# A change to a kernel

A Trainium2 kernel in raw Bass. Each change is traced through the code before it is run; then its result is given, and at the end why.

## The inputs

From the reference program:

~~~python
D_MODEL = 1024
BATCH = 1
SEQ = 1024
DEPTH = 2
GRID_W = 64
CTX_LEN = 256
CONV_WIDTH = 3
D_CONV = 512
N_DIFF_HEADS = 4
DIFF_QK_DIM = 64
DIFF_V_DIM = 128
D_ATTN = N_DIFF_HEADS * DIFF_V_DIM
N_FOURIER_GROUPS = 8
FOURIER_GROUP = D_MODEL // N_FOURIER_GROUPS
D_FF = 4 * D_MODEL
Q_BLOCK = 128
ROPE_BASE = 10000.0
LN_EPS = 1e-6
SUBLN_EPS = 1e-5
DEEPNORM_ALPHA = (2.0 * DEPTH) ** 0.25
DEEPNORM_BETA = (8.0 * DEPTH) ** -0.25
N_EVEN = (DEPTH + 1) // 2
N_ODD = DEPTH // 2
COL_CONV = 3 * D_CONV
COL_Q = N_DIFF_HEADS * 2 * DIFF_QK_DIM
COL_K = N_DIFF_HEADS * 2 * DIFF_QK_DIM
COL_V = D_ATTN
Q0 = COL_CONV
K0 = Q0 + COL_Q
V0 = K0 + COL_K
D_IN = V0 + COL_V
DEPTH_2 = 1
N_META = 16
D_MIX = D_MODEL
D_POOL = D_MIX // 4
POOL_WINDOWS = (2, 4, 8, 16)
POOL_GROUPS = len(POOL_WINDOWS)
POOL_GW = D_POOL // POOL_GROUPS
D_CONV_2 = D_MIX // 4
CONV_K = 31
D_RNN = D_MIX - D_POOL - D_CONV_2
RG_HEADS = 8
RG_HD = D_RNN // RG_HEADS
RG_CONV_K = 4
RG_C = 8.0
D_FF_2 = 4 * D_MODEL
def setup_inputs(seed=0):
    out = dict(first_inputs(seed))
    for name, value in second_inputs(seed + 1).items():
        if name != "x":
            out[name + "_2"] = value
    return out
def setup_inputs(seed=0):
    import zlib
    import numpy as np
    out = dict(_drawn_inputs(seed))
    spreads = {}
    factors = {'ctx': 4.651,
     'ada_b': 4.2,
     'lambda_qk': 8.0,
     'subln_g': 8.0,
     'convb_dw_b_2': 6.079,
     'convb_ln_g_2': 3.813,
     'convb_ln_b_2': 8.0,
     'rg_b_a_2': 31.682,
     'rg_b_x_2': 8.0,
     'pool_scale_2': 3.05}
    for name, (base, spread) in spreads.items():
        noise = np.random.default_rng([zlib.crc32(name.encode()), seed]).standard_normal(out[name].shape)
        drawn = base * np.exp(spread * noise) if base else spread * noise
        out[name] = __import__('jax').numpy.asarray(drawn.astype(out[name].dtype))
    for name, factor in factors.items():
        out[name] = (out[name] * factor).astype(out[name].dtype)
    return out
~~~

## The kernel

This version passes the check below. Parts that the changes do not touch are left out, as marked.

~~~python
import math
from contextlib import ExitStack
import numpy as np
import concourse.bass as bass
from concourse import mybir
P = 128
F32 = mybir.dt.float32
F32R = mybir.dt.float32r
ALU = mybir.AluOpType
ACT = mybir.ActivationFunctionType
AX_X = mybir.AxisListType.X
T = 1024
D = 1024
TT = T // P
KT = D // P
CH = 512
NCH = T // CH
TPC = CH // P
CTX = 256
CTT = CTX // P
D_FF = 4096
# ... lines 22 to 31 left out
META = 16
# ... lines 33 to 38 left out
N_PAGE = 13
# ... lines 40 to 43 left out
PAIRS = D_FF // (2 * P)
# ... lines 45 to 47 left out
STEPS_OF = 4
# ... lines 49 to 54 left out
    start, at, groups = {}, 0, []
# ... lines 56 to 67 left out
        self.sem, self.step, self.of = sem, step, of
        self.count, self.value = 0, {}
    def inc(self, *key):
        self.count += self.step
        if key and key in self.value and self.value[key] != self.count:
            raise ValueError(f"{self.sem} {key} is signalled twice or in another order")
        self.value[key] = self.count
        return self.sem, self.step
    def also(self, *key):
        self.value[key] = self.count
    def at(self, *key):
        if key not in self.value and not self.of.counting:
            raise KeyError(f"{self.sem} {key}")
        return self.sem, self.value.get(key, 0)
    def now(self):
        return self.sem, self.count
# ... lines 84 to 86 left out
    def wait_ge(self, sem, value):
        if value > self.seen.get(id(sem), 0):
            self.seen[id(sem)] = value
            self.engine.wait_ge(sem, value)
# ... lines 91 to 96 left out
    def take(self, on, key, *free, slot=None):
        if slot is None:
            slot = self.n % self.size
            self.n = slot + 1
        for signal, of in self.free[slot]:
            on.wait_ge(*signal.at(*of))
        self.free[slot] = free
        self.where[key] = slot
        return slot
    def of(self, *key):
        return self.where.get(key, 0)
# ... lines 108 to 113 left out
    def __init__(self, pieces, after=None, gate=None, zero=False, size=UNIT, ada=None, att=None,
                 two_phase=None):
        self.pieces, self.after, self.gate, self.zero = pieces, after, gate, zero
        self.size, self.ada, self.att, self.two_phase = size, ada, att, two_phase
        self.spot, self.before, self.left_by = None, [], ()
class Kernel:
# ... lines 120 to 131 left out
    def flag(self, name, step=1):
# ... lines 133 to 137 left out
    def place(self, name, at, shape, dtype=F32):
        return self.nc.alloc_sbuf_tensor_at(name, shape, dtype, offset=self.base + at)
    def allocate(self):
        self.base = (self.nc.sbuf_base + 31) // 32 * 32
        self.col_at, self.col_groups, n_cols = vector_columns()
        at = 0
# ... lines 144 to 155 left out
        self.eps = sb("eps", [P, 3])
        self.small = sb("small", [P, N_SMALL, 16])
# ... lines 158 to 167 left out
        raw_at = at
# ... lines 169 to 172 left out
        u_at = at
# ... lines 174 to 176 left out
        self.H = sb("H", [P, TT, D])
# ... lines 178 to 184 left out
        KB = 1024
        place = self.place
        self.page = place("page", raw_at, [P, N_PAGE, 2, CH])
        self.page_r = place("page_r", raw_at, [P, N_PAGE, 2, CH], F32R)
        self.act_page = place("act_page", r_at, [P, 2 * FB, 2, CH])
# ... lines 190 to 192 left out
        self.ada_land = place("ada_land", self.temp_at + 6 * KB, [P, UNIT])
# ... lines 194 to 238 left out
        assert xc_at + 24 * TM + 32 <= r_at + 44 * KB and self.base + at <= self.nc.sbuf_usable_end, (at, xc_at - r_at)
        half = [P, HALF_K, CH]
        self.pair_raw = [place(f"pair_raw{i}", r_at + (16 + 8 * i) * KB, [P, KT, 2, P]) for i in range(2)]
        self.stash = {(0, 0): place("stash00", r_at + 16 * KB, half), (0, 1): place("stash01", r_at + 24 * KB, half),
                      (1, 0): place("stash10", raw_at + 12 * KB, half), (1, 1): place("stash11", m_at, half)}
        self.row_sum = {"5": place("row_sum5", h_at, [P, 2, HALF_K, CH], F32R),
                        "6": place("row_sum6", h_at + 16 * KB, [P, 2, HALF_K, CH], F32R),
# ... lines 246 to 251 stand in the diff
        self.d_q = dram("d_q", (HEADS, P, T))
        self.d_k = dram("d_k", (HEADS, P, T))
# ... lines 254 to 257 left out
        self.d_h = {name: dram(f"d_h_{name}", (TT, P, D)) for name in TWO_PHASE}
        self.d_act = {name: dram(f"d_act_{name}", (len(PRODUCTS), PAIRS, P, CH)) for name in TWO_PHASE}
        self.banks, self.act_temp, self.stages, self.smalls = Ring(8), Ring(3), Ring(4), Ring(N_SMALL)
# ... lines 261 to 263 left out
        self.up_done, self.down_done = s("up_done"), s("down_done")
        self.gate_turned, self.pe_done, self.ada_taken = s("gate_turned"), s("pe_done"), s("ada_taken")
        self.cc_ok, self.rooted, self.hat_ok = s("cc_ok"), s("rooted"), s("hat_ok")
# ... lines 267 to 269 left out
        self.act_done, self.normed = s("act_done"), s("normed")
        self.ada_row_ok = s("ada_row_ok")
        self.consts_ok, self.cols_ok, self.lam_ok = s("consts_ok"), s("cols_ok"), s("lam_ok")
        self.step, self.measured, self.scaled = s("dve_step"), s("measured"), s("scaled")
        self.ada_x_ok, self.mod_ok, self.lo, self.gated_ok = s("ada_x_ok"), s("mod_ok"), s("lo"), s("gated_ok")
        self.h_added, self.gate_spread = s("h_added"), s("gate_spread")
# ... lines 276 to 289 left out
        self.lambda_in, self.cos_in, self.sin_in, self.conv_read = d("lambda_in"), d("cos_in"), d("sin_in"), d("conv_read")
        self.out_store = [d(f"out_store{i}") for i in range(9)]
# ... lines 292 to 297 stand in the diff
        self.gelu_out, self.gelu_back = [d(f"gelu_out{i}") for i in range(3)], [d(f"gelu_back{i}") for i in range(4)]
    def columns(self, name, i=0, n=1):
        at = self.col_at[name] + i
# ... lines 301 to 305 left out
    def plan_units(self):
        a = self.a
        units = []
        def up(w, col):
            v = w[:, col:col + P].rearrange("(k p) m -> p k m", p=P)
            units.append(Unit([(lambda r: r[:].rearrange("p (k m) -> p k m", k=KT), v)]))
        def down(w, row, gate=None):
# ... lines 313 to 353 left out
        def queries(h):
            for half in range(2):
                units.append(Unit(twice(self.d_q, h, 0, half * CH, CH, 0) + twice(self.d_q, h, 1, half * CH, CH, CH),
                                  after=both("q", h), att=("q", h, half)))
        for h in range(HEADS):
# ... lines 359 to 363 left out
            units.append(Unit(twice(self.d_kc, h, 0, 0, CTX, 0) + twice(self.d_kc, h, 1, 0, CTX, CTX) +
                              [(lambda r, h=h: self.V[h % 2][:, T:KEYS].rearrange("p (k n) -> p k n", k=CTT),
                                v[:, TT:TT + CTT, :])],
                              after=[("kc", h), ("v", TT), ("v", TT + 1)], att=("x", h, 0)))
            units.append(Unit([(lambda r: r[:, 0:T].rearrange("p (k n) -> p k n", k=TT), v[:, 0:TT, :])],
                              after=[("v", t) for t in range(TT)], att=("v", h, 0)))
# ... lines 370 to 406 left out
        order, blk_first = {}, {}
# ... lines 408 to 423 left out
        self.first, at = {}, 0
# ... lines 425 to 433 left out
    def place_units(self):
        conv, mix, fout, in2 = (self.first[name] for name in ("conv", "mix", "fout", "in2"))
        slots = dict(zip(range(mix, mix + 8), (0, 1, 2, 3, 4, 0, 1, 2)))
# ... lines 437 to 439 left out
        left = [[] for _ in range(N_PAGE)]
        ring = 0
        for u in self.units:
            if u.two_phase:
                name = u.two_phase[0]
                for page, step in zip((9, 10, 11, 12, 0, 1, 2, 3), (3, 3, 2, 2, 1, 1, 0, 0)):
# ... lines 446 to 452 stand in the diff
                self.place_mlp_unit(u, left)
# ... lines 454 to 518 left out
        u.before = [("product", (name, blk - 1), "6")] if blk and (what, j) == ("u", 1) else left[hi] + (left[lo] if early else [])
        left[hi] = left[lo] = [("done", u.s)]
# ... lines 521 to 523 left out
        u.hi, u.lo = (self.page_r[:, page].rearrange("p a n -> p (a n)") for page in (hi, lo))
# ... lines 525 to 538 left out
    def wait_left(self, on, ends):
        for kind, *of in ends:
            if kind == "done":
                on.wait_ge(*self.free_slot(*of))
            elif kind == "weight":
# ... lines 544 to 551 stand in the diff
                on.wait_ge(*(self.ada_taken if of[0].ada[:2] in ((0, 1), (0, 0)) else self.ada_x_ok).at(*of[0].ada))
            else:
                on.wait_ge(*(self.att_lo.at("w", of[0].s) if of[0].att else self.low_done(of[0].s)))
    def product_done(self, stage, p):
        return self.down_done.at(stage, p, TPC - 1)
def sync_program(k, sp):
    on = Waits(sp)
    a, at = k.a, 0
    for g, used in enumerate(k.col_groups):
        sp.dma_start(k.temp[g][0:used, 0:P], a["vectors"][at:at + used, :]).then_inc(*k.vec_in[g].inc())
        at += used
    for u in k.units:
# ... lines 564 to 571 left out
        for dst, src in u.pieces:
            sp.dma_start(dst(u.raw), src).then_inc(*k.landing(u).inc())
# ... lines 574 to 580 left out
def act_hi(k, act, on, hi, src, *key):
    return act.copy(hi, src).then_inc(*k.hi.inc(*key))
def dve_lo(k, dve, on, lo, src, hi, *key):
    on.wait_ge(*k.hi.at(*key))
    return dve.tensor_tensor(lo, src, hi.bitcast(F32), ALU.subtract).then_inc(*k.lo.inc(*key))
# ... lines 586 to 607 left out
    before = {4: 0, 5: 1, 6: 4, 7: 6}
# ... lines 609 to 640 left out
def dve_mod(k, dve, on, layer, part, conds=1):
# ... lines 642 to 644 left out
    bias = k.columns("ada_b", 48 * layer + KT * part, KT)
# ... lines 646 to 651 left out
    banks = [k.banks.take(on, ("gate", layer, which, i), (k.gate_ok, (layer, which))) for i in range(2)]
# ... lines 653 to 703 left out
def act_root(k, act, on, rows, *key):
    s = k.small[0:rows, k.smalls.of(*key), :]
    on.wait_ge(*k.measured.at(*key))
    act.activation(s[:, 14:15], s[:, 13:14], ACT.Sqrt, bias=k.eps[0:rows, 0:1]).then_inc(*k.rooted.inc(*key))
# ... lines 708 to 727 left out
        banks = [k.banks.take(on, ("ada row", part, half), (k.ada_row_ok, (part, half))) for half in range(2)]
# ... lines 729 to 761 left out
def act_start(k, act, on):
# ... lines 763 to 768 left out
    def hat(t):
        src, dst, _ = token_tile(k, t)
        act_root(k, act, on, P, "x", t)
        scale, bias = scale_bias(k, P, False, "x", t)
        on.wait_ge(*k.scaled.at("x", t))
        act.activation(dst, src, ACT.Identity, bias=bias, scale=scale).then_inc(*k.hat_ok.inc("x", t))
        load(t + 3)
# ... lines 776 to 787 left out
def dve_start(k, dve, on):
# ... lines 789 to 792 left out
    at = 0
# ... lines 794 to 808 left out
    def hat(t):
        src, _, landed = token_tile(k, t)
        on.wait_ge(*landed.at("in"))
        dve_measure(k, dve, on, src, P, D, False, "x", t)
        dve_scale(k, dve, on, P, False, "x", t)
# ... lines 814 to 827 left out
def pe_turn_chunk(k, pe, on, stage, c, src, ready, groups=range(KT), slots=(None,)):
# ... lines 829 to 848 left out
def dve_turn_chunk(k, dve, on, stage, c, between=None):
# ... lines 850 to 955 left out
def act_project(k, act, on):
    on.wait_ge(*k.mod_ok.at(0, 0))
    scale, shift = (lambda i: k.mod[:, 0, 8 + i:9 + i]), (lambda i: k.mod[:, 0, i:i + 1])
    nothing = lambda: None
    def context():
        on.wait_ge(*k.turned.at("ctx", KT // 2 - 1))
        for j in range(KT):
            t = k.act_temp.take(on, ("ctx", j), (k.lo, ("uc", j)))
            v = k.temp[t]
            act.activation(v[:, 0:CTX], k.bank("ctx", j // 2)[:, (j % 2) * CTX:(j % 2 + 1) * CTX], ACT.Identity,
                           bias=k.mod_ctx[:, j:j + 1], scale=k.mod_ctx[:, 8 + j:9 + j]).then_inc(*k.taken.inc("ctx", j))
# ... lines 967 to 1162 left out
    for part, (first, n) in enumerate(SCORE_PARTS):
# ... lines 1164 to 1169 left out
    (first, n), b = T_PARTS[part], T_BANKS[part]
# ... lines 1171 to 1220 left out
    k.banks.n = 6
# ... lines 1222 to 1257 left out
def act_attention(k, act, on):
# ... lines 1259 to 1265 left out
        first, n = T_PARTS[part]
        act_hi(k, act, on, k.PT[i % 2][:, first:first + n, :].rearrange("p k n -> p (k n)"),
               k.psum[:, T_BANKS[part], 0:n * P], "PT", i, part)
    def exponential(i, c):
# ... lines 1270 to 1279 left out
        act.activation(dst[:], score_columns(k, c), ACT.Exp, bias=sm[:, c:c + 1],
                       accum_out=sm[:, 2 + c:3 + c]).then_inc(*k.exp_done.inc(c, i))
    for i in range(len(STEPS) + 4):
# ... lines 1283 to 1302 left out
        if i >= 4:
# ... lines 1304 to 1306 left out
            act.activation(k.temp[3][:, 0:P], k.O[qt // TPC][:, qt % TPC, h * P:(h + 1) * P], ACT.Square,
                           accum_out=k.sumsq[:, qt, h:h + 1]).then_inc(*k.act_done.inc("sumsq", i - 4))
# ... lines 1309 to 1312 left out
    dve.tensor_tensor(k.stage[n][:], k.bank("up", "project", ("conv", CONV_LAST), c), k.cv[1][:, c * CH:(c + 1) * CH],
                      ALU.mult).then_inc(*k.dve_done.inc("conv", CONV_LAST, c))
# ... lines 1315 to 1388 left out
def pe_down_tile(k, pe, on, stage, tt, units, operands, ready, slots=(None, None)):
    banks = [k.banks.take(on, ("down", stage, tt, half), (k.h_added, (stage, tt, half)), slot=slots[half]) for half in range(2)]
# ... lines 1391 to 1403 left out
    for tt in range(2):
# ... lines 1405 to 1408 left out
        for tt in range(2):
# ... lines 1410 to 1429 left out
def pe_conv_tile(k, pe, on, tt, slots=(None, None)):
# ... lines 1431 to 1441 left out
    for tt in range(TT):
        if tt in HEADS_AT:
# ... lines 1444 to 1451 left out
    for tt in range(TT):
# ... lines 1453 to 1458 left out
    act.activation(ss, ss, ACT.Sqrt, bias=k.eps[:, 1:2], scale=1.0 / P).then_inc(*k.rooted.inc("sumsq"))
# ... lines 1460 to 1471 left out
    for tt in range(TT):
        act_boundary(k, act, on, BOUNDARY[0], tt)
def dve_mix_out(k, dve, on):
# ... lines 1475 to 1485 left out
    for tt in range(TT):
# ... lines 1487 to 1499 left out
    ready = lambda tt: on.wait_ge(*k.h_added.at("mix0", tt, 1))
    for tt in range(TT):
# ... lines 1502 to 1506 left out
class Boundary:
    def __init__(self, name, down, rows, rms, scale, shift, from_u, fourier=False):
        self.name, self.down, self.rows, self.rms = name, down, rows, rms
        self.scale, self.shift, self.from_u, self.fourier = scale, shift, from_u, fourier
        self.order = FOLD_ORDER if fourier else tuple(range(TT))
        self.on_pool = TT - 2 if from_u else TT - 1
    @property
# ... lines 1514 to 1520 stand in the diff
    def place(self, k, tt):
        if self.fourier:
            return k.XF[:, tt, :]
        if self.from_u and tt < TPC:
            return k.XHall[:, tt, :]
        return k.XH[tt // TPC][:, tt % TPC, :]
# ... lines 1527 to 1529 left out
        return self.from_u and not self.rows and tt in (5, 7)
    def hat(self, k, tt):
        return (k.dve_hat if self.on_vector(tt) else k.hat_ok).at(self.name, tt)
    def gained(self, k, tt):
        if not self.rows:
            return k.h_added.at(self.down, tt, 1)
        return (k.pool_gained if self.by_pool(tt) else k.dve_gained).at(self.name, tt)
    def place_free(self, k, on, tt):
        if self.held_back(tt):
            on.wait_ge(*k.down_done.at(self.down, TT - 1, 1))
# ... lines 1540 to 1546 stand in the diff
            on.wait_ge(*k.up_done.at(self.down, FB - 1, 0 if self.fourier and tt < TPC else NCH - 1))
        elif self.name == "post0":
# ... lines 1549 to 1553 left out
    def u_free(self, k, on, c):
        if self.from_u:
            on.wait_ge(*k.down_done.at(self.down, TPC - 1 if c == 0 else TT - 1, 1))
        elif self.behind and c == 0:
            on.wait_ge(*k.lo.at("weight", self.behind, STEPS_OF * FIRST_DONE - 1))
            on.wait_ge(*k.folded.at(self.behind, "down", 1, "6", STEPS_OF - 1))
        elif self.behind:
            on.wait_ge(*k.up_done.at(self.behind, "4", PAIRS - 1))
        else:
            on.wait_ge(*k.up_done.at(self.down, FB - 1, c))
# ... lines 1564 to 1584 left out
        pe_turn_chunk(k, pe, on, b.name, 0, [b.place(k, t) for t in range(TPC)], lambda t: on.wait_ge(*b.hat(k, t)),
                      groups)
# ... lines 1587 to 1593 left out
    pe_turn_chunk(k, pe, on, b.name, 1, [b.place(k, t) for t in range(TPC, TT)], lambda t: on.wait_ge(*b.hat(k, t)))
def act_hat(k, act, on, b, t):
    if not b.on_vector(t):
        b.place_free(k, on, t)
        scale, bias = scale_bias(k, P, b.rms, b.name, "pre", t)
# ... lines 1599 to 1601 left out
def act_normed(k, act, on, b, t):
    h = k.H[:, t, :]
    scale, bias = scale_bias(k, P, False, b.name, "post", t)
    on.wait_ge(*k.scaled.at(b.name, "post", t))
    act.activation(h, h, ACT.Identity, bias=bias, scale=scale).then_inc(*k.normed.inc(b.name, t))
def act_last_tile(k, act, on, b, n):
    def roots(which, *tiles):
        for t in tiles:
            act_root(k, act, on, P, b.name, which, t)
    def hats(*tiles):
        for t in tiles:
            act_hat(k, act, on, b, t)
    def units(n):
        for s in b.late_units(k, n):
            act_weights(k, act, on, s)
    if n < TPC:
        roots("post", n)
        if n >= 2:
            roots("pre", n - 2)
        act_normed(k, act, on, b, n)
        return
    if n == TPC:
        hats(0, 1, 2, 3)
    if n == TT - 3:
        act_turn_chunk(k, act, on, b.name, 0, lambda i: b.scale(k, i), lambda i: b.shift(k, i),
                       lambda: b.u_free(k, on, 0))
    roots("post", n)
    if b.by_pool(n):
        act_normed(k, act, on, b, n)
    if n == TT - 2:
        roots("pre", 4)
        hats(4)
        units(1)
    if n == TT - 1:
        roots("pre", 5)
        hats(5)
        roots("pre", 6)
        hats(6)
        roots("pre", 7)
        hats(7)
def act_first_half_rest(k, act, on, b, t):
    act_root(k, act, on, P, b.name, "pre", t)
def act_fold_tile(k, act, on, b, n):
    root = lambda which, at: act_root(k, act, on, P, b.name, which, b.order[at])
    hat = lambda at: act_hat(k, act, on, b, b.order[at])
# ... lines 1647 to 1666 left out
def act_boundary(k, act, on, b, tt):
    def hat(t):
        act_hat(k, act, on, b, t)
# ... lines 1670 to 1711 left out
def dve_gain(k, dve, on, b, t):
    h = k.H[:, t, :]
    mean, scale = k.small[:, k.smalls.of(b.name, "post", t), 12:13], scale_bias(k, P, True, b.name, "post", t)[0]
    on.wait_ge(*k.scaled.at(b.name, "post", t))
    on.wait_ge(*k.row_g_in.at(b.name))
    on.wait_ge(*k.row_b_in.at(b.name))
    dve.scalar_tensor_tensor(h, h, mean, k.row_g[:], ALU.subtract, ALU.mult).then_inc(*k.step.inc())
    on.wait_ge(*k.step.now())
    dve.scalar_tensor_tensor(h, h, scale, k.row_b[:], ALU.mult, ALU.add).then_inc(*k.dve_gained.inc(b.name, t))
def dve_norm_measure(k, dve, on, b, which, t):
    if which == "pre":
        on.wait_ge(*b.gained(k, t))
    else:
        on.wait_ge(*k.h_added.at(b.down, t, 1))
    dve_measure(k, dve, on, k.H[:, t, :], P, D, b.rms if which == "pre" else False, b.name, which, t)
def dve_norm_scale(k, dve, on, b, which, t):
    dve_scale(k, dve, on, P, b.rms if which == "pre" else not b.by_pool(t), b.name, which, t)
def dve_last_tile(k, dve, on, b, n):
    measure = lambda which, t: dve_norm_measure(k, dve, on, b, which, t)
    scale = lambda which, t: dve_norm_scale(k, dve, on, b, which, t)
    def units(n):
        for s in b.late_units(k, n):
            dve_weights(k, dve, on, s)
    measure("post", n)
    if n < TPC:
        if n >= 2:
            measure("pre", n - 2)
        scale("post", n)
        if n >= 2:
            scale("pre", n - 2)
        return
    if n < TT - 2:
        if n == TT - 3:
            dve_turn_chunk(k, dve, on, b.name, 0)
        scale("post", n)
        return
    if n == TT - 2:
        measure("pre", 4)
        scale("post", 6)
        scale("pre", 4)
    else:
        units(1)
        measure("pre", 5)
        scale("post", 7)
        scale("pre", 5)
        dve_gain(k, dve, on, b, 7)
        measure("pre", 6)
        measure("pre", 7)
        scale("pre", 6)
        scale("pre", 7)
def dve_fold_tile(k, dve, on, b, n, add, table):
    measure = lambda which, at: dve_norm_measure(k, dve, on, b, which, b.order[at])
    scale = lambda which, at: dve_norm_scale(k, dve, on, b, which, b.order[at])
# ... lines 1765 to 1797 left out
def dve_boundary(k, dve, on, b, tt):
# ... lines 1799 to 1804 left out
    def hat(t):
        if b.held_back(t) and b.on_vector(t):
            s, bias = scale_bias(k, P, b.rms, b.name, "pre", t)
            b.place_free(k, on, t)
            on.wait_ge(*k.scaled.at(b.name, "pre", t))
            dve.tensor_scalar(b.place(k, t), k.H[:, t, :], s, bias, ALU.mult, ALU.add).then_inc(*k.dve_hat.inc(b.name, t))
# ... lines 1811 to 1848 left out
    hat(TT - 1)
# ... lines 1850 to 1852 left out
def pool_rows(k, pool, b):
    layer, which = b.rows
# ... lines 1855 to 1861 stand in the diff
        on.wait_ge(*k.row_b_in.at(b.name))
        pool.tensor_tensor(h, h, k.row_g[:], ALU.mult).then_inc(*k.pool_step.inc())
# ... lines 1864 to 1901 left out
    at = k.first[name] + 2 * FB * (blk + 1) + j
# ... lines 1903 to 1931 left out
def pe_up_tile(k, pe, on, stage, u, i, c, before, slot=None):
# ... lines 1933 to 1942 left out
    at = k.banks.n
# ... lines 1944 to 1955 left out
    k.banks.n = (at + TPC) % 8
# ... lines 1957 to 2013 left out
    at = ADA_LANDS[e]
# ... lines 2015 to 2029 left out
def act_up_tile(k, act, on, stage, i, c, ada=()):
# ... lines 2031 to 2081 left out
        for tt in range(TPC, TT):
# ... lines 2083 to 2102 left out
    tt = rows * TPC + t
# ... lines 2104 to 2183 left out
        for tt in range(TPC, TT):
# ... lines 2185 to 2245 left out
    at = PAIR_ORDER.index(n) - 1
# ... lines 2247 to 2250 left out
    before = result_before(what, n)
# ... lines 2252 to 2254 left out
    elif what in ("11", "12", "21", "22") and result_slot(what, n) < 6:
# ... lines 2256 to 2264 left out
    k.banks.take(on, (name, p, n), freed, slot=bank)
# ... lines 2266 to 2270 left out
CHAIN_BANKS, OTHER_BANKS = (1, 2, 5, 7), (0, 3, 4, 6)
DOWN_ORDER = ("1", "7", "6", "5", "4", "3", "2") * 2
DOWN_STEPS = len(DOWN_ORDER) * STEPS_OF
def down_act(k, g, part):
    return k.act_page_r[:, 2 * ((g + 2) % 4) + part]
# ... lines 2276 to 2289 left out
def pe_down_product(k, pe, on, name, i, after=None):
    p = DOWN_ORDER[i]
    banks = CHAIN_BANKS if p in CHAIN else OTHER_BANKS
    first, last = p in ("1", "2", "7"), i == len(DOWN_ORDER) - 1
# ... lines 2294 to 2305 left out
    for d in range(2 if last else STEPS_OF):
        for t in range(TPC):
            m = part(d, t)
            if d == STEPS_OF - 1:
                m.then_inc(*k.down_done.inc(name, i, t))
        if d < STEPS_OF - 1:
            m.then_inc(*k.down_done.inc(name, "step", STEPS_OF * i + d))
        else:
            k.down_done.also(name, "step", STEPS_OF * i + d)
    if last:
        for t in range(TPC):
            for d in range(2, STEPS_OF):
                m = part(d, t)
            m.then_inc(*k.down_done.inc(name, i, t))
# ... lines 2320 to 2329 stand in the diff
        pe_up_tile(k, pe, on, stage, ups[i], i, c, before, {(0, 1): 7, (1, 1): 4}.get((i, c)))
        k.freed[ups[i].s] = k.up_done, (stage, i, c)
    for p in ("1", "2", "7"):
        pe_up_product(k, pe, on, name, p, PLAIN)
    for n in range(PLAIN, PAIRS):
        pe_up_product(k, pe, on, name, "6", n)
        if n + 1 < PAIRS:
# ... lines 2337 to 2348 left out
def act_row_sum(k, act, on, name, p, before, part=None):
# ... lines 2350 to 2362 left out
def dve_row_sum(k, dve, on, name, p, part=None):
# ... lines 2364 to 2403 left out
def dve_weight_sums(k, dve, on, name, n, first=True, middle=True, last=True):
# ... lines 2405 to 2430 left out
def act_result(k, act, on, name, what, n):
# ... lines 2432 to 2441 left out
    act.activation(out, out, ACT.Square).then_inc(*k.squared.inc(name, what, n))
# ... lines 2443 to 2465 left out
    wait_result_slot(k, on, name, "S4", n)
    dve.tensor_tensor(s4, c22, s2, ALU.subtract).then_inc(*k.folded.inc(name, "S4", n))
# ... lines 2468 to 2482 stand in the diff
    else:
        on.wait_ge(*(k.odd_in if p in ("2", "3") else k.even_in)[d].at(name, s))
# ... lines 2485 to 2491 left out
def act_down_weight(k, act, on, name, i, d):
# ... lines 2493 to 2495 left out
    else:
        on.wait_ge(*k.folded.at(name, "down", s, p, d))
    if g == DOWN_STEPS - 1:
        on.wait_ge(*k.up_done.at(name, "4", PAIRS - 1))
    elif g >= 2:
        on.wait_ge(*k.down_done.at(name, "step", g - 2))
    else:
        for last in (("1", "2"), ("7", "6"))[g]:
            on.wait_ge(*k.up_done.at(name, last, PAIRS - 1))
# ... lines 2505 to 2511 left out
def dve_down_sums(k, dve, on, name, i, d):
    s = i // len(PRODUCTS)
    for p, e in DOWN_SUMS_AFTER.get((i % len(PRODUCTS), d), ()):
        step = STEPS_OF * len(PRODUCTS) * s + e
# ... lines 2516 to 2523 left out
            dve.tensor_tensor(b11, b12, b11, ALU.subtract).then_inc(*k.folded.inc(name, "down", s, "5", e))
            on.wait_ge(*k.folded.now())
            dve.tensor_tensor(b12, b22, b12, ALU.subtract).then_inc(*k.folded.inc(name, "down", s, "7", e))
# ... lines 2527 to 2532 left out
            dve.tensor_tensor(t2, b22, b11, ALU.subtract).then_inc(*k.folded.inc(name, "down", s, "6", e))
        else:
            wait_rows(k, on, name, "2", s, e)
            on.wait_ge(*k.lo.at("weight", name, step + STEPS_OF * DOWN_ORDER.index("6")))
            dve.tensor_tensor(t2, b21, t2, ALU.subtract).then_inc(*k.folded.inc(name, "down", s, "4", e))
def dve_down_add(k, dve, on, name, i, t):
    tt, cols = down_tile(i, t)
    h = k.H[:, tt, cols * CH:(cols + 1) * CH]
    on.wait_ge(*k.down_done.at(name, i, t))
    earlier = [e for e in range(i) if QUARTER[DOWN_ORDER[e]] == QUARTER[DOWN_ORDER[i]]]
    if earlier:
        on.wait_ge(*k.h_added.at(name, earlier[-1], t))
# ... lines 2545 to 2550 left out
    m.then_inc(*k.h_added.inc(name, i, t))
    if i >= len(PRODUCTS) and DOWN_ORDER[i] in ("4", "2"):
        k.h_added.also(name, tt)
        k.h_added.also((name, BLOCKS - 1), tt, 1)
FIRST_DONE = len(DOWN_ORDER) - 3
def act_pre_square(k, act, on, b, t):
    s = k.small[:, k.smalls.of(b.name, "pre", t), :]
    on.wait_ge(*b.gained(k, t))
    on.wait_ge(*k.act_done.now())
    act.activation(k.ada_land[:], k.H[:, t, :], ACT.Square, scale=D ** -0.5, accum_out=s[:, 13:14]).then_inc(
# ... lines 2561 to 2581 stand in the diff
    copy = lambda p, n: n < PAIRS and act_up_copy(k, act, on, name, p, n)
    result = lambda what, n: n < PAIRS and act_result(k, act, on, name, what, n)
# ... lines 2584 to 2638 left out
    for i in range(len(DOWN_ORDER)):
        for d in range(STEPS_OF):
            if (i, d) == (0, 1):
                act_down_act(k, act, on, name, 2)
            elif (i, d) != (0, 0):
                act_down_act(k, act, on, name, STEPS_OF * i + d + 1)
                act_down_weight(k, act, on, name, i, d)
            if after:
                act_behind_step(k, act, on, after, i, d)
            elif i == FIRST_DONE + 1:
                act_final_square(k, act, on, name, d)
                act_final_root(k, act, on, d)
# ... lines 2651 to 2659 stand in the diff
    for t in range(TPC, TT):
        act_final_square(k, act, on, name, t, 0)
# ... lines 2662 to 2664 left out
def act_final_square(k, act, on, name, tt, half=None):
    cols = slice(0, D) if half is None else slice(half * CH, (half + 1) * CH)
    if half == 1:
        on.wait_ge(*k.h_added.at(name, len(DOWN_ORDER) - 2, tt - TPC))
    else:
        on.wait_ge(*k.h_added.at(name, tt))
    on.wait_ge(*k.act_done.now())
    m = act.activation(k.fold_temp[0][:, cols], k.H[:, tt, cols], ACT.Square, accum_out=final_sums(k, tt, half or 0))
    m.then_inc(*k.act_done.inc("final", tt, half))
    if half == 1:
        on.wait_ge(*k.act_done.now())
        act.activation(final_sums(k, tt, 1), final_sums(k, tt, 1), ACT.Identity, bias=k.eps[:, 0:1],
                       scale=1.0 / D).then_inc(*k.act_done.inc("final rest", tt))
def act_final_root(k, act, on, tt):
    on.wait_ge(*k.act_done.now())
    act.activation(final_sums(k, tt, 2), final_sums(k, tt, 0), ACT.Sqrt,
                   bias=k.eps[:, 0:1] if tt < TPC else final_sums(k, tt, 1), scale=1.0 / D).then_inc(
        *k.rooted.inc("final", tt))
def dve_final(k, dve, on, tt):
    h, scale = k.H[:, tt, :], final_sums(k, tt, 3)
    on.wait_ge(*k.rooted.at("final", tt))
# ... lines 2686 to 2689 left out
def dve_two_phase(k, dve, on, name, before, after=None):
# ... lines 2691 to 2745 left out
    dve_result_sums(k, dve, on, name, PAIRS - 1)
    gate("1", 0, 2)
    gate("1", 0, 3)
    for i in range(len(DOWN_ORDER)):
        for d in range(STEPS_OF):
            if (i, d) == (0, 1):
                dve_down_act(k, dve, on, name, 2)
# ... lines 2753 to 2759 stand in the diff
            if after:
                dve_behind_step(k, dve, on, after, i, d)
            elif 0 <= at < TPC:
                dve_final(k, dve, on, at)
            dve_down_sums(k, dve, on, name, i, d)
# ... lines 2765 to 2776 stand in the diff
        if t:
            dve_final(k, dve, on, TPC + t - 1)
    dve_final(k, dve, on, TT - 1)
def pool_two_phase(k, pool, on, name, before):
    for t in range(TT):
        on.wait_ge(*before.gained(k, t))
        pool.dma_start(k.d_h[name][t], k.H[:, t, :]).then_inc(*k.h_pool[t].inc("spill", name))
    def store(what, n):
# ... lines 2785 to 2787 left out
        pool.dma_start(k.d_act[name][label, n], result(k, what, n)).then_inc(
# ... lines 2789 to 2802 left out
def sync_two_phase(k, sp, on, name, w1, w2):
    for n in range(PLAIN, PAIRS):
# ... lines 2805 to 2812 left out
        sp.dma_start(k.pair_raw[n % 2][:], src).then_inc(*k.pair_in[n % 2].inc(name, n))
    rows = w2.rearrange("(s d n h p) m -> s d h p n m", s=2, d=STEPS_OF, n=2, h=2)
    def evens(s, d):
        if s:
            on.wait_ge(*k.lo.at("weight", name, STEPS_OF * DOWN_ORDER.index("5") + d))
            on.wait_ge(*k.folded.at(name, "down", 0, "6", d))
        else:
            on.wait_ge(*k.up_done.at(name, "2", PAIRS - 1))
        sp.dma_start(k.even_raw[d // 2][:, 2 * (d % 2):2 * (d % 2) + 2, :], rows[s, d, 0]).then_inc(*k.even_in[d].inc(name, s))
    def odds(s, d):
        if s:
            on.wait_ge(*k.lo.at("weight", name, STEPS_OF * DOWN_ORDER.index("2") + d))
        elif d < 2:
            on.wait_ge(*k.up_done.at(name, "4", PAIRS - 1))
        else:
            for what in (("11", "12", "S1"), ("21", "22", "S2", "S4"))[d - 2]:
                on.wait_ge(*result_stored(k, name, what, PAIRS - 1))
            on.wait_ge(*k.folded.at(name, "S4", PAIRS - 1))
            if d == 2:
                on.wait_ge(*result_stored(k, name, "11", PAIRS - 2))
        sp.dma_start(k.page[:, ODD_PAGE[d]:ODD_PAGE[d] + 2].rearrange("p n a m -> p n (a m)"), rows[s, d, 1]).then_inc(
            *k.odd_in[d].inc(name, s))
    def acts(g):
        p = DOWN_ORDER[g // STEPS_OF]
# ... lines 2837 to 2852 stand in the diff
            sp.dma_start(k.H[:, t, :], k.d_h[name][t]).then_inc(*k.h_back[t].inc(name))
    acts(0)
    evens(0, 0)
    evens(0, 1)
# ... lines 2857 to 2878 stand in the diff
            evens(1, d)
        elif i == 7:
            odds(1, d)
# ... lines 2882 to 2893 left out
def dve_odd_fold(k, dve, on, t):
# ... lines 2895 to 2900 left out
    on.wait_ge(*b.hat(k, t))
    on.wait_ge(*b.hat(k, t + ODD_TILES))
# ... lines 2903 to 2991 left out
def y1_parts(k, part, g, half):
# ... lines 2993 to 2998 left out
    down = y[:, 4:512].rearrange("p (n b a) -> p a b n", b=2, a=2)[:, 0, :, ::-1]
    return ((ps[:, 0:2 * n].rearrange("p (a n) -> p a n", a=2), down), (ps[:, 256:512], y[:, 511::-2]),
            (ps[:, 2 * n:2 * n + 2], y[:, 2::-2]))
def act_fourier(k, act, on):
# ... lines 3003 to 3005 left out
    def odds(g):
        on.wait_ge(*k.pe_done.at("odd", g))
        if g == 0:
            on.wait_ge(*k.dve_done.at("even fold", 0, EVEN_TILES - 1))
        act.activation(k.odd_hi[:, g], k.bank("odd", g).rearrange("p (a n) -> p a n", a=2), ACT.Copy,
                       scale=k.mod[:, 1, 8 + g:9 + g]).then_inc(*k.hi.inc("odd", g))
# ... lines 3012 to 3041 left out
def dve_fourier(k, dve, on):
# ... lines 3043 to 3059 left out
    def odds(g):
        on.wait_ge(*k.hi.at("odd", g))
        dve.scalar_tensor_tensor(k.odd_lo[:, g], k.bank("odd", g).rearrange("p (a n) -> p a n", a=2),
                                 k.mod[:, 1, 8 + g:9 + g], k.odd_hi[:, g].bitcast(F32), ALU.mult,
                                 ALU.subtract).then_inc(*k.lo.inc("odd", g))
# ... lines 3065 to 3189 left out
def pe_turn_back(k, pe, on):
    for pair in range(TPC):
        c = pair // 2
        if pair % 2 == 0:
            back = [k.banks.take(on, ("back", c, j), (k.taken, ("z", c, j))) for j in range(2)]
# ... lines 3195 to 3255 left out
def pe_small(k, pe, on, c):
    small = k.unit("small")
# ... lines 3258 to 3773 left out
~~~

## The check

Each version is built for the chip and then run in the instruction-level simulator with its race detector on. The run must end, and the outputs must be finite and agree with the reference within bounds. A version can fail by a data race, a semaphore race, a deadlock, NaN or inf, wrong values, a read of memory that it has not written, or a refusal by the build. The simulator fills memory that was never written with NaN and refuses most reads of bytes that still belong to an earlier tile.

## Change 1, to the kernel above

~~~diff
--- before.py
+++ after.py
@@ -246,6 +246,8 @@
                         "3": place("row_sum3", r_at, [P, 2, HALF_K, CH], F32R)}
         self.even_raw = [place(f"even_raw{i}", u_at + 32 * i * KB, [P, 4, D]) for i in range(2)]
         self.last_weight = place("last_weight", u_at + 56 * KB, [P, 2, 2, CH], F32R)
+        self.act_land = [place("act_land0", raw_at + 32 * KB, [P, 2, CH])] + [
+            place(f"act_land{i}", u_at + (44 + 4 * i) * KB, [P, 2, CH]) for i in (1, 2)]
         self.tee = place("tee", u_at + 16 * KB, [P, SUPER, CH])
         self.psum = self.stack.enter_context(self.nc.psum_tensor("psum", [P, 8, CH], F32))
         dram = lambda name, shape: self.nc.dram_tensor(name, shape, F32, kind="Internal").ap()
@@ -292,6 +294,7 @@
         self.h_back = [d(f"h_back{i}") for i in range(TT)]
         self.pair_in = [d(f"pair_in{i}") for i in range(2)]
         self.act_in = [d(f"act_in{i}") for i in range(4)]
+        self.act_land_in = [d(f"act_land_in{i}") for i in range(3)]
         self.even_in = [d(f"even_in{i}") for i in range(STEPS_OF)]
         self.odd_in = [d(f"odd_in{i}") for i in range(STEPS_OF)]
         self.row_g_in, self.row_b_in, self.meta_in = d("row_g_in"), d("row_b_in"), d("meta_in")
@@ -446,7 +449,7 @@
                     left[page] = [("weight", name, DOWN_STEPS - 1 - step)]
                 left[6] = left[7] = [("step", name, DOWN_STEPS - 3)]
                 left[4] = left[5] = [("step", name, DOWN_STEPS - 2)]
-                left[8] = [("up", name, PAIRS - 1)]
+                left[8] = [("act", name, DOWN_STEPS - 1)]
                 continue
             if u.spot:
                 ring = 0
@@ -544,8 +547,8 @@
                 on.wait_ge(*self.lo.at("weight", *of))
             elif kind == "step":
                 on.wait_ge(*self.down_done.at((of[0], BLOCKS - 1), TT - 1, 1))
-            elif kind == "up":
-                on.wait_ge(*self.up_done.at(of[0], "5", of[1]))
+            elif kind == "act":
+                on.wait_ge(*self.lo.at("act", *of))
             elif kind == "product":
                 on.wait_ge(*self.product_done(*of))
             elif of[0].ada:
@@ -1514,7 +1517,7 @@
     def behind(self):
         return self.down[0] if self.down[0] in TWO_PHASE else None
     def by_pool(self, tt):
-        return tt in self.order[:self.on_pool]
+        return tt in self.order[:self.on_pool] and not (self.behind and tt < TPC)
     @property
     def next(self):
         return {"post0": "mlp0", "post2": "mlp1", "pre4": "mlp2"}[self.name]
@@ -1540,7 +1543,7 @@
         elif self.behind and tt < TPC:
             on.wait_ge(*k.lo.at("weight", self.behind, STEPS_OF * (FIRST_DONE + 1) - 1))
         elif self.behind and tt < TT - 2:
-            on.wait_ge(*k.up_done.at(self.behind, "4", PAIRS - 1))
+            on.wait_ge(*k.lo.at("act", self.behind, DOWN_STEPS - 1))
         elif self.behind:
             on.wait_ge(*k.down_done.at(self.down, TT - 1, 1))
         elif not self.from_u:
@@ -1855,7 +1858,7 @@
     pool.dma_start(k.row_g[:], k.a["ln_g"][layer, which].partition_broadcast(P)).then_inc(*k.row_g_in.inc(b.name))
     pool.dma_start(k.row_b[:], k.a["ln_b"][layer, which].partition_broadcast(P)).then_inc(*k.row_b_in.inc(b.name))
 def pool_boundary(k, pool, on, b):
-    for t in b.order[:b.on_pool]:
+    for t in filter(b.by_pool, b.order):
         h = k.H[:, t, :]
         on.wait_ge(*k.normed.at(b.name, t))
         on.wait_ge(*k.row_g_in.at(b.name))
@@ -2320,10 +2323,11 @@
             k.down_done.also((name, BLOCKS - 1), TPC + t, 1)
             if after and t == 1:
                 pe_turn_chunk(k, pe, on, after.name, 0, [after.place(k, e) for e in range(TPC)],
-                              lambda e: on.wait_ge(*after.hat(k, e)), slots=CHAIN_BANKS)
+                              lambda e: on.wait_ge(*after.hat(k, e)), slots=CHAIN_BANKS + OTHER_BANKS[0:2] + CHAIN_BANKS[0:2])
 def pe_two_phase(k, pe, on, name, before, after=None):
     stage = (name, 0)
     ups = [mlp_unit(k, name, 0, "u", j) for j in range(FB)]
+    k.banks.n = 1
     for i, c in up_order(0):
         if (i, c) == (FB - 1, 0):
             pe_boundary_rest(k, pe, on, before)
@@ -2468,15 +2472,24 @@
 def down_pairs(g):
     first = SUPER * (g // (DOWN_STEPS // 2)) + 2 * (g % STEPS_OF)
     return first, first + 1
+def down_act_raw(k, g):
+    return k.act_page[:, 2 * ((g + 2) % 4) + 1] if g < 4 else k.act_land[(g - 4) % 3][:]
+def down_act_in(k, g):
+    return k.act_in[g] if g < 4 else k.act_land_in[(g - 4) % 3]
+def down_act_free(k, on, name, g):
+    if g >= 4:
+        on.wait_ge(*k.down_done.at(name, "step", g - 4))
 def act_down_act(k, act, on, name, g):
     if g >= DOWN_STEPS:
         return
-    on.wait_ge(*k.act_in[g % 4].at(name, g))
-    act_hi(k, act, on, down_act(k, g, 0), k.act_page[:, 2 * ((g + 2) % 4) + 1], "act", name, g)
+    on.wait_ge(*down_act_in(k, g).at(name, g))
+    down_act_free(k, on, name, g)
+    act_hi(k, act, on, down_act(k, g, 0), down_act_raw(k, g), "act", name, g)
 def dve_down_act(k, dve, on, name, g):
     if g >= DOWN_STEPS:
         return
-    dve_lo(k, dve, on, down_act(k, g, 1), k.act_page[:, 2 * ((g + 2) % 4) + 1], down_act(k, g, 0), "act", name, g)
+    down_act_free(k, on, name, g)
+    dve_lo(k, dve, on, down_act(k, g, 1), down_act_raw(k, g), down_act(k, g, 0), "act", name, g)
 def wait_rows(k, on, name, p, s, d):
     if name in GATE_OF:
         on.wait_ge(*k.folded.at(name, "gate", p, s, d))
@@ -2561,21 +2574,36 @@
         *k.act_done.inc("pre", b.name, t))
     on.wait_ge(*k.act_done.now())
     act.activation(s[:, 14:15], s[:, 13:14], ACT.Sqrt, bias=k.eps[:, 0:1]).then_inc(*k.rooted.inc(b.name, "pre", t))
+def act_post_stats(k, act, on, b, t):
+    s, h = k.small[:, k.smalls.of(b.name, "post", t), :], k.H[:, t, :]
+    on.wait_ge(*k.h_added.at(b.down, t, 1))
+    on.wait_ge(*k.act_done.now())
+    act.activation(k.ada_land[:], h, ACT.Identity, scale=1.0 / D, accum_out=s[:, 12:13]).then_inc(
+        *k.act_done.inc("mean", b.name, t))
+    on.wait_ge(*k.act_done.now())
+    act.activation(s[:, 14:15], s[:, 12:13], ACT.Copy, scale=-1.0).then_inc(*k.act_done.inc("less", b.name, t))
+    on.wait_ge(*k.act_done.now())
+    act.activation(k.ada_land[:], h, ACT.Square, bias=s[:, 14:15], accum_out=s[:, 13:14]).then_inc(
+        *k.act_done.inc("post", b.name, t))
+    on.wait_ge(*k.act_done.now())
+    act.activation(s[:, 14:15], s[:, 13:14], ACT.Sqrt, bias=k.eps[:, 0:1], scale=1.0 / D).then_inc(
+        *k.rooted.inc(b.name, "post", t))
 def act_behind_step(k, act, on, b, i, d):
-    if i == FIRST_DONE + 1:
-        act_root(k, act, on, P, b.name, "post", d)
-        act_normed(k, act, on, b, d)
-    t = STEPS_OF * (i - FIRST_DONE - 1) + d - 2
-    if 0 <= t < TPC:
-        act_pre_square(k, act, on, b, t)
+    at = STEPS_OF * (i - FIRST_DONE - 1) + d
+    if 0 <= at - 1 < TPC:
+        act_post_stats(k, act, on, b, at - 1)
+    if 0 <= at - 4 < TPC:
+        act_pre_square(k, act, on, b, at - 4)
 def dve_behind_step(k, dve, on, b, i, d):
-    if i == FIRST_DONE + 1:
-        dve_norm_measure(k, dve, on, b, "post", d)
-        dve_norm_scale(k, dve, on, b, "post", d)
-        k.smalls.take(on, (b.name, "pre", d))
-    t = STEPS_OF * (i - FIRST_DONE - 1) + d - 3
-    if 0 <= t < TPC:
-        dve_norm_scale(k, dve, on, b, "pre", t)
+    at = STEPS_OF * (i - FIRST_DONE - 1) + d
+    if 0 <= at < TPC:
+        k.smalls.take(on, (b.name, "post", at))
+        k.smalls.take(on, (b.name, "pre", at))
+    if 0 <= at - 2 < TPC:
+        dve_norm_scale(k, dve, on, b, "post", at - 2)
+        dve_gain(k, dve, on, b, at - 2)
+    if 0 <= at - 5 < TPC:
+        dve_norm_scale(k, dve, on, b, "pre", at - 5)
 def act_two_phase(k, act, on, name, before, after=None):
     row = lambda p, *part: act_row_sum(k, act, on, name, p, before, *part)
     op = lambda p, n: n < PAIRS and act_up_weight(k, act, on, name, p, n)
@@ -2651,9 +2679,9 @@
     if after:
         act_weights(k, act, on, k.first["in2"])
         for t in range(TPC, TT):
+            act_last_tile(k, act, on, after, t)
             if t == TPC + 1:
                 act_weights(k, act, on, k.first["in2"] + 1)
-            act_last_tile(k, act, on, after, t)
         return
     for t in range(TPC, TT):
         act_final_square(k, act, on, name, t, 1)
@@ -2753,7 +2781,7 @@
             elif (i, d) != (0, 0):
                 dve_down_act(k, dve, on, name, STEPS_OF * i + d + 1)
                 dve_down_weight(k, dve, on, name, i, d)
-            if d == 0 and i:
+            if i and d == (2 if i == 1 else 0):
                 for t in range(TPC):
                     dve_down_add(k, dve, on, name, i - 1, t)
             at = STEPS_OF * (i - FIRST_DONE - 1) + d - 1
@@ -2765,12 +2793,13 @@
             if i in (5, 6):
                 gate("17"[i - 5], 1, d)
     if after:
+        dve_norm_scale(k, dve, on, after, "pre", TPC - 1)
         dve_weights(k, dve, on, k.first["in2"])
         for t in range(TPC):
             dve_down_add(k, dve, on, name, len(DOWN_ORDER) - 1, t)
+            dve_last_tile(k, dve, on, after, TPC + t)
             if t == 1:
                 dve_weights(k, dve, on, k.first["in2"] + 1)
-            dve_last_tile(k, dve, on, after, TPC + t)
         return
     for t in range(TPC):
         dve_down_add(k, dve, on, name, len(DOWN_ORDER) - 1, t)
@@ -2837,16 +2866,18 @@
         what = {label: of for of, label in STORED_AS.items()}[p]
         for n in down_pairs(g):
             on.wait_ge(*result_stored(k, name, what, n))
-        if g >= 4:
-            on.wait_ge(*k.down_done.at(name, "step", g - 4))
+        if g >= 7:
+            on.wait_ge(*k.lo.at("act", name, g - 3))
+        elif g >= 4:
+            on.wait_ge(*k.up_done.at(name, "5" if g == 4 else "4", PAIRS - 1))
         elif g >= 2:
             on.wait_ge(*k.up_done.at(name, "3", PAIRS - 1))
         else:
             on.wait_ge(*k.lo.at("op", name, "4", PAIRS - 2 + g))
             on.wait_ge(*k.lo.at("op", name, "3", PAIRS - 2 + g))
         first = down_pairs(g)[0]
-        sp.dma_start(k.act_page[:, 2 * ((g + 2) % 4) + 1], k.d_act[name][int(p) - 1, first:first + 2].rearrange(
-            "n p t -> p n t")).then_inc(*k.act_in[g % 4].inc(name, g))
+        sp.dma_start(down_act_raw(k, g), k.d_act[name][int(p) - 1, first:first + 2].rearrange(
+            "n p t -> p n t")).then_inc(*down_act_in(k, g).inc(name, g))
     def back(*tiles):
         on.wait_ge(*k.up_done.at(name, "5", PAIRS - 1))
         for t in tiles:
@@ -2857,22 +2888,14 @@
     acts(1)
     evens(0, 2)
     evens(0, 3)
-    acts(2)
-    acts(3)
-    odds(0, 0)
-    odds(0, 1)
-    acts(4)
-    back(4, 5)
-    acts(5)
-    odds(0, 2)
-    back(6, 7)
-    acts(6)
-    odds(0, 3)
-    acts(7)
-    back(0, 1)
-    acts(8)
-    back(2, 3)
-    for g in range(9, DOWN_STEPS):
+    for g in (4, 5, 6, 2, 3):
+        acts(g)
+    for d in range(STEPS_OF):
+        odds(0, d)
+    for g, t in ((7, 4), (8, 6), (9, 0), (10, 2)):
+        back(t, t + 1)
+        acts(g)
+    for g in range(11, DOWN_STEPS):
         acts(g)
         i, d = g // STEPS_OF, g % STEPS_OF
         if i == 4:
~~~

### Trace

1. Inventory, in diff order.
 - `act_land`: three [P,2,CH] buffers of 4 KB, at raw_at+32 KB, u_at+48 KB and u_at+52 KB.
 - Three DMA semaphores, `act_land_in`.
 - `left[8]` now names ("act", name, 55); `wait_left` maps it to `lo.at("act", ...)`.
 - `by_pool` drops tiles 0..3 of a behind boundary; `place_free` for tiles 4, 5 waits lo act 55; `pool_boundary` filters.
 - `pe_turn_chunk` gets eight slots; `k.banks.n = 1`.
 - `down_act_raw/in/free` split landing from operand.
 - `act_post_stats` is new; both behind steps are rescheduled.
 - In the tails, `act_last_tile`/`dve_last_tile` move before the in2+1 weights.
 - `dve_down_add` of product 0 moves to (1,2); a trailing `dve_norm_scale(..., "pre", TPC - 1)` is added.
 - `acts` waits change and the sync order is rewritten.

2. Placement. A page is 2*512*4 = 4 KB, so raw_at+32 KB is page 8. `even_raw[1]` covers u_at+32..48 KB and `last_weight` covers 56..64 KB, so land1 (48..52) and land2 (52..56) fit exactly between them. `tee` starts at 16 KB; were SUPER 8 it would end at 32. No SBUF growth. Whether some left-out buffer uses 48..56 during the down phase is not printed. The old wait for tiles 4 and 5 (up "4") and for 6 and 7 (down_done) agrees with hats at 48..56 and 56..64.

3. Does a landing overwrite earlier readers? g=4 goes to page 8 after `up_done "5"`, the same signal the old `left[8]` used. g=5 and g=6 go to the u region after `up_done "4"`, the old signal for tiles 4 and 5. g=7 reuses land0 (3%3=0) after `lo act 4`. That lo followed `on.wait_ge(*k.hi.at(*key))`, so both readers are finished. g=55 gives 51%3=0, land0; 54 is land2, 53 is land1. `lo act 55` is the last act increment, so it covers page 8 and tiles 4 and 5. Closed.

4. Are the operand pages guarded now that the DMA no longer waits on the PE? Operands of g lie on pages 2*((g+2)%4) and the next one, read by step g-4. `down_act_free` waits `"step", g - 4` on both ACT and DVE. For g<4 the raw is still in place, with the old waits and its own `act_in[g]`. Each land semaphore has one DMA in flight, since g waits lo of g-3. This meets the Trainium skill's DMA page, which wants one semaphore per in-flight slot.

5. Does the sync order 0,1,4,5,6,2,3, odds, then back/acts pairs deadlock? acts(4..6) wait only stored results of early pairs and the up products; no printed wait of theirs needs a down step. odds(0,d) wait up "4" and result stores, also down-free. ACT at (0,1) wants act 2, which arrives late but does arrive.
 acts(7) needs lo act 4, from DVE (0,3). acts(8) needs lo 5, from (1,0); acts(9) needs lo 6, from (1,1). back(2,3) therefore issues once (1,1) is done.

6. `dve_down_add` of product 0 now stands at (1,2). DVE there first does `dve_down_act` 7, whose load depends on lo 4. Then it may need any H tile: back(0,1) sits behind acts(8) and back(2,3) behind acts(9), needing lo 6 at most. At (1,2) this does not hang. The loop from 11 reaches i==4 at g=16, where evens wait lo weight 12, earlier than acts 16's lo 13.

7. Can `back` overwrite live bytes, having lost the step waits? H held row_sum5 and row_sum6 in the up phase. Before any back, the queue has passed up "3", "4" and "5" for the last pair, plus the stores awaited by odds(0,2) and odds(0,3). Those cover more up work than the printed "5" wait alone. The exact position of the last "6" product is left out; product "6" of a pair is issued in the loop ahead of what follows it in the printed fragment.

8. Statistics. FIRST_DONE is 11, DOWN_ORDER[11] is "4", and its add runs at (12,0), before the behind step. ACT at=1 does post(0) after `h_added`. s12 = sum(x/D), s14 = -mean, s13 = sum((x-mean)^2), then s14 = sqrt(s13/D+eps). Every link has `act_done.now()`, and the final sqrt rewrites s14 only after the square that read it. `dve_norm_scale` uses rms form because `not b.by_pool(t)` is true, and `dve_gain` reads s12 and that scale. The variance is over D, as in layer norm. Shapes and functions are ones already used.

9. Behind schedule: DVE at=2 gains tile 0, ACT at=4 squares it after `b.gained` (now dve_gained), DVE at=5 scales pre. The last trip: post(3) at=4, gain(3) at=5, square(3) at=7, and scale pre 3 would be at=8, beyond 7; the added trailing line does it. No cycle: ACT needs DVE two steps back, DVE needs ACT one step back. The pool handles 4, 5, 6 by the same predicate, and DVE gains 7.

10. Small slots: ACT writes s without seeing DVE's take. Takes keep their former order post0, pre0, post1, and so on. The write follows `h_added`, long after the previous boundary's readers. The post take has no frees, but its last reader in the behind tiles, `dve_gain` on DVE, increments `dve_gained`, which ACT waits for before its square.

11. Turn slots (1,2,5,7,0,3,1,2). If "2" runs on OTHER_BANKS, t=0 and t=1 filled banks 0 and 3. Taking them must wait for the adds of (13,0) and (13,1). DVE issues both before `dve_last_tile(5)`, where the turn is consumed, so no cycle. The second 1 and 2 wait for groups 0 and 1, which ACT and DVE take without needing t=2. The slot indexing inside `pe_turn_chunk` is left out.

12. Tail order: the in2+1 weights after tile 5 are moved alike on ACT and DVE, so hi precedes lo in each. `k.banks.n = 1` only changes which bank is taken; takes still wait for frees. The up order and its consumers are left out, so a stall there cannot be excluded.

13. Weighing: nothing printed breaks. The riskiest new access is the landing into u_at+48..56 KB and its reuse, closed by `on.wait_ge(*k.lo.at("act", name, g - 3))`, the up "4" wait and the new `place_free`. Remaining risks are the bank ring restart and hidden users of that space. The forecast is a pass.

Verdict before the run: it passes the check (chance of passing: 75 in 100).

### Result

The version passed the check. It also gave the right result on a Trainium2 chip.

## Why change 1 passed

A near version failed with a semaphore race:

~~~text
SemaphoreRace: SP (I-27910) increments semaphore 213:act_in1 from 16 to 32 and is not ordered after Activation (I-18119)'s wait for it >= 16, which can be met by SP (I-27900) (incremented it to 16) and also by this update: on hardware the wait may pass after either.
~~~

From that version to this one:

~~~diff
--- before.py
+++ after.py
@@ -295,4 +295,5 @@
         self.pair_in = [d(f"pair_in{i}") for i in range(2)]
         self.act_in = [d(f"act_in{i}") for i in range(4)]
+        self.act_land_in = [d(f"act_land_in{i}") for i in range(3)]
         self.even_in = [d(f"even_in{i}") for i in range(STEPS_OF)]
         self.odd_in = [d(f"odd_in{i}") for i in range(STEPS_OF)]
@@ -2474,4 +2475,6 @@
 def down_act_raw(k, g):
     return k.act_page[:, 2 * ((g + 2) % 4) + 1] if g < 4 else k.act_land[(g - 4) % 3][:]
+def down_act_in(k, g):
+    return k.act_in[g] if g < 4 else k.act_land_in[(g - 4) % 3]
 def down_act_free(k, on, name, g):
     if g >= 4:
@@ -2480,5 +2483,5 @@
     if g >= DOWN_STEPS:
         return
-    on.wait_ge(*k.act_in[g % 4].at(name, g))
+    on.wait_ge(*down_act_in(k, g).at(name, g))
     down_act_free(k, on, name, g)
     act_hi(k, act, on, down_act(k, g, 0), down_act_raw(k, g), "act", name, g)
@@ -2875,5 +2878,5 @@
         first = down_pairs(g)[0]
         sp.dma_start(down_act_raw(k, g), k.d_act[name][int(p) - 1, first:first + 2].rearrange(
-            "n p t -> p n t")).then_inc(*k.act_in[g % 4].inc(name, g))
+            "n p t -> p n t")).then_inc(*down_act_in(k, g).inc(name, g))
     def back(*tiles):
         on.wait_ge(*k.up_done.at(name, "5", PAIRS - 1))
~~~

The easiest place to break was the landing semaphores. The removed code issued g>=4 after `k.down_done.at(name, "step", g - 4)`, so act 1 was already used before g=5 raised `act_in[5 % 4]`. The change drops that wait: g=5 now waits on its stored results and `k.up_done` "4" but on no down step, and SP issues 4, 5, 6 before 2 and 3. Nothing printed then places ACT's wait for g=1, or g=1's own increments, before g=5's increments.

The near version kept `act_in[g % 4]`. Its message names `act_in1` going from 16 to 32 against Activation's wait for 16. The first two loads that SP puts on `act_in[1]` are g=1 and g=5, so I-27900, which raised it to 16, is g=1 and I-27910 is g=5.

This version's `return k.act_in[g] if g < 4 else k.act_land_in[(g - 4) % 3]` separates them: within a stage `act_in[1]` serves g=1 alone. On the land semaphores g=4, 5, 6 come first, and from g=7 `on.wait_ge(*k.lo.at("act", name, g - 3))` orders each reuse after ACT's wait, because that lo follows the hi, which follows the wait. That one line also frees the buffer.

The message supplies the rule. The Trainium skill's DMA page explains the harm: with two DMAs in flight on one semaphore, the later one's early increments can fill the count. The near version was not run on a chip.

The trace in hindsight. The forecast was right. Step 4 decided it: "Each land semaphore has one DMA in flight, since g waits lo of g-3", with g<4 on "its own `act_in[g]`". It did not spell out g=1 against g=5 on a shared semaphore, the pair the near version met. Step 13 ranked buffer space first; from g=7 the same lo wait orders the reuse of buffer and semaphore alike, but g=1 against g=5 is closed only by the separate semaphores.

Step 6's "earlier than acts 16's lo 13" is unproven: in (3,0) `dve_down_act` 13 stands before `dve_down_weight`, whose key is left out. Steps 2, 7, 10, 11 and 12 lean on left-out lines; "If "2" runs on OTHER_BANKS" is a guess. The checked run and the chip run met no hang or wrong value from the u_at+48..56 KB space, the eight turn slots or `k.banks.n = 1`.

To carry over. When a DMA load is issued earlier by replacing a wait on its consumer, check every semaphore it shares with an earlier load: where the consumer waits for the earlier count alone and not for the total of both loads, the later increment must still be ordered after that wait or after the increments which that wait counted, or the loads need separate semaphores.
